# A change to a kernel

A Trainium2 kernel in raw Bass. Each change is traced through the code before it is run; then its result is given, and at the end why.

## The inputs

From the reference program:

~~~python
D_MODEL = 1024
BATCH = 1
SEQ = 512
DEPTH = 1
RET_HEADS = 4
RET_QK_DIM = 128
RET_V_DIM = 256
RET_CHUNK = 128
RET_QK_WIDTH = RET_HEADS * RET_QK_DIM
RET_V_WIDTH = RET_HEADS * RET_V_DIM
ROPE_BASE = 10000.0
SGU_GROUPS = 4
SGU_GROUP_DIM = 256
SGU_CHUNK = 128
SGU_WIDTH = SGU_GROUPS * SGU_GROUP_DIM
IN_WIDTHS = (RET_QK_WIDTH, RET_QK_WIDTH, RET_V_WIDTH, RET_V_WIDTH, SGU_WIDTH, SGU_WIDTH, D_MODEL, D_MODEL)
IN_WIDTH = 7168
IN_SPLITS = (512, 1024, 2048, 3072, 4096, 5120, 6144)
PEER_HEADS = 8
PEER_N_KEYS = 128
PEER_N_EXPERTS = PEER_N_KEYS * PEER_N_KEYS
PEER_KEY_DIM = 256
PEER_HALF = PEER_KEY_DIM // 2
PEER_TOPK = 16
PEER_TOKEN_BLOCK = 128
N_MOD = 6
EPS = 1e-6
_first_inputs = first_inputs
_narrow_inputs = first_inputs
DEPTH_2 = 2
CTX_LEN = 256
GRID_W = 64
BLOCK = 128
WINDOW = 128
NEG_INF = -1e30
H_A = 8
HKV_A = 2
G_A = H_A // HKV_A
HD_A = 64
SCALE_A = HD_A ** -0.5
H_B = 8
Q_LORA = 384
KV_LORA = 256
NOPE_B = 64
ROPE_B = 32
V_B = 64
W_C = 512
def setup_inputs(seed=0):
    out = dict(first_inputs(seed))
    for name, value in second_inputs(seed + 1).items():
        if name != "x":
            out[name + "_2"] = value
    return out
def setup_inputs(seed=0):
    import zlib
    import numpy as np
    out = dict(_drawn_inputs(seed))
    spreads = {}
    factors = {'c_2': 2.751,
     'ctx_2': 42.282,
     'c_ctx_2': 41.87,
     'b_mod_2': 8.0,
     'g_pre_2': 8.0,
     'g_post_2': 8.0,
     'sink_2': 8.0,
     'g_qa_2': 64.0,
     'w_qb_2': 37.139,
     'g_kva_2': 64.0,
     'w_kvb_2': 36.604,
     'conv_w_2': 2.753}
    for name, (base, spread) in spreads.items():
        noise = np.random.default_rng([zlib.crc32(name.encode()), seed]).standard_normal(out[name].shape)
        drawn = base * np.exp(spread * noise) if base else spread * noise
        out[name] = jnp.asarray(drawn.astype(out[name].dtype))
    for name, factor in factors.items():
        out[name] = (out[name] * factor).astype(out[name].dtype)
    return out
~~~

## The kernel

This version passes the check below. Parts that the changes do not touch are left out, as marked.

~~~python
import numpy as np
import concourse.bass as bass
from concourse import mybir
from contextlib import ExitStack
P = 128
D = 1024
T = 512
C = 256
A = T + C
KD = D // P
TX, TA = T // P, A // P
EPS = 1e-6
# ... lines 13 to 17 left out
HA, HDA, HB, NOPE, ROPE, VB = 8, 64, 8, 64, 32, 64
QKB = NOPE + ROPE
QL, KVL = 3, 2
# ... lines 21 to 24 left out
RING = 8
# ... lines 26 to 37 left out
KPT, GES = 8, 8
# ... lines 39 to 82 left out
        self.jobs, self.by_key, self.ranks = [], {}, {"A": 0, "V": 0}
# ... lines 84 to 86 left out
    def chunk(self, key, what, split=True):
# ... lines 88 to 98 left out
    def job(self, key, owner, frees=(), bank=None):
        j = Job()
        j.key, j.owner, j.fill, j.rank = key, owner, len(self.jobs), self.ranks[owner]
        j.bank = j.fill % RING if bank is None else bank
        j.before = self.in_bank.get(j.bank)
        self.in_bank[j.bank] = j
        j.split = min(len(self.splits) - 1 + self.look, self.limit)
        self.ranks[owner] += 1
        self.jobs.append(j)
        assert key not in self.by_key
        self.by_key[key] = j
        for c in frees:
            self.free[self.chunk_at[c]] = j.fill + 1
    def summed(self, key):
        self.summing[self.chunk_at[key]] = len(self.summing) + 1
def units(kind, l):
    out = []
    for heads in ([(h, h + 4) for h in range(4)] if kind == "A" else [(h,) for h in range(HB)]):
        for qb in range(TX):
            lo, hi = (max(qb - 1, 0), min(qb + 2, TX)) if kind == "A" else (0, TX)
# ... lines 119 to 124 left out
def make_plan():
    p = Plan()
    def lin(key, what, owner, n, cols=("x",)):
# ... lines 128 to 131 left out
    def rows(key, what, owner, beside, means=False):
# ... lines 133 to 226 left out
    for l in range(LAYERS):
        upd = l < LAYERS - 1
# ... lines 229 to 272 left out
        def rows_out(kind, us, u):
            _, _, lo, hi = us[u]
# ... lines 275 to 295 left out
        def attend_b():
            us = units("B", l)
            n = len(us) // 2
            for i in range(n + 2):
# ... lines 300 to 305 left out
                if 1 <= i <= n:
                    for u in (2 * i - 2, 2 * i - 1):
                        rows_out("B", us, u)
                if i >= 2:
                    p.job(("Y", "B", l, i - 2), "V")
        def heads(h):
            if h == 0:
                project(0)
            if h + 1 < HB:
                project(h + 1)
            else:
                p.limit = np.inf
        def project(h):
            p.chunk(("hb", l, h), ("hb", l, h), False)
            p.job(("hq", l, h, "x"), "V", [] if upd or h % 2 == 0 else [("hb", l, h)])
# ... lines 321 to 328 stand in the diff
                p.job((("z", b, l), f, c), "A", [(("z", b, l), f)] if c == xc[-1] else [])
        def branch(b):
            for f in range(2, 4):
                z_gate(b, f)
            if b < 2:
                for f in range(4):
# ... lines 335 to 418 left out
class Counts:
    def __init__(self, eng, plan):
        self.eng, self.plan = eng, plan
# ... lines 422 to 425 left out
    def inc(self, sem):
        self.made[sem.name] = self.made.get(sem.name, 0) + 1
        self.last = sem
        return 1
    def own(self):
        return self.last, self.at(self.last, self.made[self.last.name])
    def next(self, sem, n=1):
        self.taken[sem.name] = self.taken.get(sem.name, 0) + n
        return self.at(sem, self.taken[sem.name])
    def filling(self, filled, key):
        return self.at(filled, self.plan.by_key[key].fill + 1)
    def reading(self, sem, key):
        return self.at(sem, self.plan.by_key[key].rank + 1)
# ... lines 439 to 442 left out
        return (v_used, self.plan.summing[c]) if c in self.plan.summing else (filled, self.plan.free[c])
def build(nc, plan, d, out):
# ... lines 445 to 453 left out
    with ctx:
        def sb(name, shape, dt=f32):
            return ctx.enter_context(nc.sbuf_tensor(name, shape, dt))
# ... lines 457 to 461 left out
        mod = sb("mod", [P, 96, 3])
        scl1 = sb("scl1", [P, KD])
        scl2 = sb("scl2", [P, KD])
        pre = sb("pre", [P, LAYERS, 2, KD])
        post = sb("post", [P, LAYERS, 2, KD])
        rt0 = -(-nc.sbuf_base // 32) * 32
# ... lines 468 to 473 stand in the diff
        mv = sb("mv", [P, TX, 2])
        rs = sb("rs", [P, TX])
        warm = sb("warm", [P, 5])
        POOL = 45568
        pool0 = -(-nc.sbuf_base // 32) * 32
        sb("pool", [P, POOL + 8])
        def place(name, at, *dims, dt=f32):
            assert at + int(np.prod(dims)) <= POOL, name
            return nc.alloc_sbuf_tensor_at(name, [P, *dims], dt, offset=pool0 + 4 * at)
        WR = place("WR", 0, SLOTS, KD, P)
        WH, WL = place("WH", 4096, SLOTS, KD, P, dt=f32r), place("WL", 8192, SLOTS, KD, P, dt=f32r)
        X0 = 12288
        bank = [ctx.enter_context(nc.psum_tensor(f"bank{b}", [P, 512], f32)) for b in range(RING)]
        def sem(name):
            return ctx.enter_context(nc.semaphore(name))
        filled = sem("filled")
        act_read, dve_read = sem("act_read"), sem("dve_read")
        act_step, dve_step = sem("act_step"), sem("dve_step")
# ... lines 492 to 525 left out
        kt_ready = sem("kt_ready")
        hot_keys, hot_a, hot_b, hot_last = sem("hot_keys"), sem("hot_a"), sem("hot_b"), sem("hot_last")
        a_ready = sem("a_ready")
        t_full, t_hi, t_split = sem("t_full"), sem("t_hi"), sem("t_split")
        x_kept, x_back = sem("x_kept"), sem("x_back")
        res_ready = sem("res_ready")
# ... lines 532 to 537 stand in the diff
        raw_loaded, raw2_loaded, cs_ready = sem("raw_loaded"), sem("raw2_loaded"), sem("cs_ready")
        cr_ready, ch_high, ch_ready = sem("cr_ready"), sem("ch_high"), sem("ch_ready")
        resc_ready, gated_c, first_back = sem("resc_ready"), sem("gated_c"), sem("first_back")
        sink_in, sink_ready = sem("sink_in"), sem("sink_ready")
        os_ready, os_summed = sem("os_ready"), sem("os_summed")
        part_squared, mean_ready, root_ready = sem("part_squared"), sem("mean_ready"), sem("root_ready")
        out_ready = sem("out_ready")
        block = ctx.enter_context(nc.Block())
        def V(name, k=0, n=1):
            return vec[:, VEC[name] + k:VEC[name] + k + n]
        def col(t, tt):
            return t[:, tt * P:(tt + 1) * P]
        XT = place("XT", X0, KD, T)
# ... lines 551 to 596 left out
        X1 = place("X1", X0 + 4096, KD, T)
        gw = place("gw", F0 + 11264, KD, QUAD)
        Hxh, Hxl = place("Hxh", X0, KD, T, dt=f32r), place("Hxl", X0 + 4096, KD, T, dt=f32r)
        Hch, Hcl = place("Hch", X0 + 8192, KD, C, dt=f32r), place("Hcl", X0 + 10240, KD, C, dt=f32r)
        H2 = {"x": (Hxh, Hxl), "c": (Hch, Hcl)}
        B0 = X0 + 12288
        X2 = place("X2", B0 + 14336, KD, A)
        X2W = place("X2W", B0, KD, A)
        XC0 = place("XC0", B0 + 6144, KD, C)
        Cr, Cs = place("Cr", B0 + 8192, KD, C), place("Cs", B0 + 10240, KD, C)
        R4 = place("R4", B0, 3, T)
        LAT, KR = place("LAT", B0 + 1536, QL + KVL, A), place("KR", B0 + 5376, 1, A)
        SrowB = place("SrowB", B0 + 6144, 3, A)
# ... lines 610 to 615 stand in the diff
        SrowA = place("SrowA", B0 + 5376, 3, A)
        PTA = [place("PTA0", B0, 2, TX + 1, P), place("PTA1", B0 + 7680, 2, TX + 1, P)]
        least, total, esA = (place(n_, B0 + 20736 + 48 * i_, TA, HA) for i_, n_ in enumerate(("least", "total", "esA")))
        firsts = place("firsts", B0 + 20880, 8)
        M4 = place("M4", B0 + 9216, KD, A)
        vA = place("vA", B0 + 15360, TA, P)
        vT = place("vT", B0 + 7680, 1, A)
        kc, vc = tab[:, 3328:3584], tab[:, 3584:3840]
        yT = place("yT", B0, 4, A)
        y2h, y2l = place("y2h", B0 + 3072, 4, A, dt=f32r), place("y2l", B0 + 6144, 4, A, dt=f32r)
        SG, SG2 = place("SG", B0 + 19200, 2, A), place("SG2", B0 + 6144, 2, A)
        C1, ZP = place("C1", B0 + 15360, 2, A), place("ZP", B0 + 16896, 2, A + 4)
# ... lines 628 to 631 left out
        OR, squared = place("OR", B0, TX, D), place("squared", B0 + 4096, 4, TX, 256)
        sumq, mean3 = place("sumq", B0 + 8192, 4, TX), place("mean3", B0 + 8208, TX)
        rootq = place("rootq", B0 + 8216, TX)
        XB = place("XB", B0 + 15360, TX, D)
# ... lines 636 to 638 left out
        Srow = {n_: [t_[:, r, :] for r in range(3)] + [tab[:, 2560:2560 + A]]
                for n_, t_ in (("A", SrowA), ("B", SrowB))}
        PT = {"A": PTA, "B": PTB}
        def lat_sq(j):
            return SrowB[:, j, :] if j < 3 else PTB[1][:, :, :, :].rearrange("p a b c -> p a (b c)")[:, j - 3, :]
        def spread_at(f):
# ... lines 645 to 650 stand in the diff
            return slice(0, T if c == "x" else C)
        def work_c(l):
            return XC0 if l == 0 else X2W[:, :, T:A]
        @block.sync
        def _(sp):
            k = Counts(sp, plan)
            def load(n):
                if n >= SLOTS:
                    if n - SLOTS in plan.split_of:
                        sp.wait_ge(w_split, plan.split_of[n - SLOTS] + 1)
                    elif n - SLOTS in plan.mod_of:
# ... lines 662 to 679 left out
            def store_gates(tt, q):
                tb = (tt * (P // 4) + q) // 4
                sp.wait_ge(act_read, k.reading(act_read, ("g", tt, q)))
# ... lines 683 to 721 left out
            for c in range(2, NK):
# ... lines 723 to 731 left out
                t, part = (c + 4) // KPT, (c + 4) % KPT
                if 2 <= t < NK // KPT and part < GATE_PARTS:
                    load_gates(t, part * NTB // GATE_PARTS, (part + 1) * NTB // GATE_PARTS)
            for n in range(v0 + NK, len(plan.chunks)):
                load(n)
                if n == plan.chunk_at[("vac", 1)] + SLOTS:
                    sp.wait_ge(act_read, k.reading(act_read, ("xrow", KD - 1)))
                    sp.dma_start(rows_dram[:, :, :], XR[:, :, :]).then_inc(x_kept, 16)
            for t in range(TX):
                for half in range(2):
                    sp.wait_ge(out_ready, 2 * t + half + 1)
                    cols = slice(half * D // 2, (half + 1) * D // 2)
                    sp.dma_start(out[:, t, cols], XB[:, t, cols]).then_inc(out_done, 16)
            sp.wait_ge(out_done, 16 * 2 * TX)
        @block.gpsimd
        def _(pool):
# ... lines 748 to 760 left out
            for b in range(NK):
                if hot_in(b):
                    tt, q = hot_in(b)
                    n = tt * (P // 4) + q
                    if q == 0:
                        pool.wait_ge(dve_read, k.reading(dve_read, ("kt", tt)))
# ... lines 767 to 784 left out
        def _(pe):
# ... lines 786 to 794 left out
            def three(a, b):
                return [(a[0], b[0]), (a[1], b[0]), (a[0], b[1])]
            def fill(key, calls):
                before = plan.by_key[key].before
                if before:
                    free = act_read if before.owner == "A" else dve_read
                    pe.wait_ge(free, k.reading(free, before.key))
# ... lines 802 to 805 left out
            def product(key, out_cols, pairs, rows=P, tiles=None, per=1):
                def calls(b):
                    for n, (a, r) in enumerate(pairs):
                        if tiles is not None and n % per == 0:
                            pe.wait_ge(tiles, k.next(tiles))
                        yield nc.tensor.matmul(b[0:rows, out_cols], a, r, start=n == 0, stop=n == len(pairs) - 1)
                fill(key, calls)
            def in_halves(key, chunk, src, cols):
                before = plan.by_key[key].before
                free = act_read if before.owner == "A" else dve_read
                pe.wait_ge(free, k.reading(free, before.key))
# ... lines 817 to 824 left out
            def linear(key, chunk, src, cols, rows=P, tiles=None):
                wh, wl = halves(chunk)
                pairs = []
# ... lines 828 to 830 left out
            def by_tile(parts, src):
                banks = []
                for key, chunk, cols in parts:
                    before = plan.by_key[key].before
                    if before:
                        free = act_read if before.owner == "A" else dve_read
                        pe.wait_ge(free, k.reading(free, before.key))
# ... lines 838 to 847 left out
            def two_chunks(parts, src, cols):
                banks = []
                for key, _ in parts:
                    before = plan.by_key[key].before
                    free = act_read if before.owner == "A" else dve_read
                    pe.wait_ge(free, k.reading(free, before.key))
# ... lines 854 to 864 left out
            def out_rows(l):
                for pair in range(4):
# ... lines 867 to 871 left out
                    for tiles in groups:
                        for t in range(TX):
                            job = plan.by_key[(("wo", l), pair, t)]
                            if tiles[0] == 0:
                                free = act_read if job.before.owner == "A" else dve_read
                                pe.wait_ge(free, k.reading(free, job.before.key))
# ... lines 878 to 890 left out
            def token_rows(key, means=None):
                for pair in range(4):
# ... lines 893 to 898 left out
                    for t in range(TX):
                        pairs = []
# ... lines 901 to 970 left out
            def means():
                pe.wait_ge(act_read, k.reading(act_read, ("y", RET_H - 1, 1)))
# ... lines 973 to 1009 left out
            for f in range(17):
# ... lines 1011 to 1026 left out
                if f:
                    pe.wait_ge(act_read, k.reading(act_read, ("pq", f - 1)))
# ... lines 1029 to 1057 left out
            for c in range(NK):
                wh, wl = halves(("V", c))
                pe.wait_ge(t_split, k.next(t_split))
                for dd in V_ORDER:
                    if c == 0:
                        old = sums[dd].before
                        free = act_read if old.owner == "A" else dve_read
                        pe.wait_ge(free, k.reading(free, old.key))
                    pairs = three((wh[:, dd, :], wl[:, dd, :]), (ah[:, c % 4, :], al[:, c % 4, :]))
# ... lines 1067 to 1074 left out
            def first_sums():
                q = T // QUADS
                both = [plan.by_key[key] for key in (("pre", 0, "x"), ("final",))]
                for job in both:
                    free = act_read if job.before.owner == "A" else dve_read
                    pe.wait_ge(free, k.reading(free, job.before.key))
# ... lines 1081 to 1095 left out
            for l in range(LAYERS):
# ... lines 1097 to 1136 left out
                def values_out():
                    pe.wait_ge(act_read, k.reading(act_read, ("va", l, xc[-1])))
# ... lines 1139 to 1155 left out
                def attend_a():
                    us = units("A", l)
                    n = len(us) // 2
                    for i in range(n + 2):
                        if i < n and us[2 * i][1] == 0:
                            pe.wait_ge(qk_ready, k.next(qk_ready, 1 if i else 2))
                        for u, part in scores_of(us, 2 * i, 2 * i + 1) if i < n else ():
                            h, qb, lo, hi = us[u]
                            p0 = HDA * (h // 4)
                            q, kk = col(qA[p0:p0 + HDA, h % 4, :], qb), kA[p0:p0 + HDA, 0, :]
                            far = kk[:, T:A] if upd else kc[p0:p0 + HDA, :]
                            keys = far if part else kk[:, lo * P:hi * P]
# ... lines 1168 to 1177 left out
                        if i >= 2:
                            j = i - 2
                            lo, hi = us[2 * j][2:]
                            tiles = list(range(lo, hi)) + [TX, TX + 1]
                            pe.wait_ge(act_read, k.reading(act_read, ("T", "A", l, 2 * j + 1, 1 if len(tiles) > 4 else 0)
# ... lines 1183 to 1190 left out
                def project(h):
# ... lines 1192 to 1198 left out
                    for c in ("x", "c") if h % 2 == 0 else ():
                        product(("hk", l, h, c), slice(0, T if c == "x" else C),
                                [(wk[:, j, :], LAT[:, QL + j, xcols(c)]) for j in range(KVL)])
                def attend_b():
                    us = units("B", l)
                    n = len(us) // 2
                    for i in range(n + 2):
                        if i < n and us[2 * i][1] == 0:
                            h = us[2 * i][0]
                            if h == 0:
                                project(0)
                            if h + 1 < HB:
                                project(h + 1)
# ... lines 1212 to 1220 stand in the diff
                            for u in (2 * i - 2, 2 * i - 1):
                                rows_out("B", us, u)
                        if i >= 2:
                            j = i - 2
                            h, qb, lo, hi = us[2 * j]
                            tiles = list(range(lo, hi)) + [TX, TX + 1]
                            pe.wait_ge(act_read, k.reading(act_read, ("T", "B", l, 2 * j + 1, 1 if len(tiles) > 4 else 0)))
# ... lines 1228 to 1249 left out
                def merge(b):
# ... lines 1251 to 1254 left out
                    for f in range(8):
# ... lines 1256 to 1262 left out
                        for c in xc:
                            pairs = []
# ... lines 1265 to 1343 left out
        def _(act):
# ... lines 1345 to 1364 left out
            def filled_at(key):
                ahead(key)
                return k.filling(filled, key)
# ... lines 1368 to 1370 left out
            def out_of(key, dst, src_cols, func=ACT.Copy, rows=P, **kw):
                act.wait_ge(filled, filled_at(key))
# ... lines 1373 to 1375 left out
                act.activation(dst, src, func, **kw).then_inc(act_read, k.inc(act_read))
# ... lines 1377 to 1387 left out
            def shift(x, hi, scale, bias):
                for j in range(KD):
                    act.wait_ge(xr_ready, k.next(xr_ready))
                    act.activation(x[:, j, 0:T], x[:, j, 0:T], ACT.Identity,
                                   scale=scale(j), bias=bias(j)).then_inc(act_step, k.inc(act_step))
                    act.wait_ge(*k.own())
                    act.activation(hi[:, j, :], x[:, j, 0:T], ACT.Copy).then_inc(t_hi, k.inc(t_hi))
# ... lines 1395 to 1402 left out
            def high_tile(dst, src):
                act.activation(dst, src, ACT.Copy).then_inc(t_hi, k.inc(t_hi))
# ... lines 1405 to 1414 left out
            def vectors(j):
                if j >= 2:
                    act.wait_ge(filled, filled_at(("folded", j - 2)))
# ... lines 1418 to 1438 left out
            for f in range(8):
# ... lines 1440 to 1443 left out
                act.wait_ge(filled, filled_at(("qk", f)))
                b = bank[plan.by_key[("qk", f)].bank]
                act.activation(R1[:, f % 2, :], b[:, :], ACT.Copy, scale=by).then_inc(act_step, k.inc(act_step))
                act.activation(G1[0:64, f % 2, :], b[64:P, :], ACT.Copy, scale=by).then_inc(act_step, k.inc(act_step))
# ... lines 1448 to 1484 left out
            act.wait_ge(filled, filled_at(("ret_out", 7, "x")))
# ... lines 1486 to 1512 left out
            for f in range(17):
                for g in (0, 1) if f == 0 else (f + 1,) if f < 15 else ():
                    if g >= 2:
                        act.wait_ge(filled, filled_at(("sc", g - 2)))
# ... lines 1517 to 1527 left out
            def store_gelu(b):
                act.wait_ge(act_read, k.reading(act_read, ("U", b)))
                dma(ge_dram[b, :, :], geU[:, b % 2, :]).then_inc(ge_stored[b % 2], 16)
            def hot_weights(tt, q):
                n = tt * (P // 4) + q
                act.wait_ge(hot_keys, n + 1)
                for t in range(4):
                    c = 4 * q + t
                    hot = hotA[:, n % HOTS, t, :]
                    act.activation(hot, hot, ACT.Copy, scale=KT[:, tt % 2, 2, c:c + 1]).then_inc(hot_a, k.inc(hot_a))
# ... lines 1538 to 1566 left out
            S = plan.split_at
# ... lines 1568 to 1595 left out
            for l in range(LAYERS):
# ... lines 1597 to 1633 left out
                def queries_a():
                    for i, f in enumerate(KEY_FIRST):
                        if i >= 2:
                            ahead(("qa", l, KEY_FIRST[i - 1], xc[-1]))
                            act.wait_ge(qk_ready, (HB + len(KEY_FIRST)) * l + HB + i - 1)
# ... lines 1639 to 1642 left out
                        act.wait_ge(filled, filled_at(key))
                        b, turn = bank[plan.by_key[key].bank], SG[:, i % 2, 0:T]
                        act.activation(R4[:, i % 2, :], b[:, :], ACT.Copy).then_inc(act_step, k.inc(act_step))
                        for at in (0, 64):
                            act.activation(turn[at:at + 32, :], b[at + 32:at + 64, :], ACT.Copy)\
                                .then_inc(act_step, k.inc(act_step))
                        act.activation(turn[96:P, :], b[64:96, :], ACT.Copy).then_inc(act_step, k.inc(act_step))
# ... lines 1650 to 1652 left out
                def rows_out(kind, us, j):
                    if j >= 2:
                        act.wait_ge(filled, filled_at(("Y", kind, l, j - 2)))
# ... lines 1656 to 1664 left out
                def softmax_row(kind, us, u):
                    h, qb, lo, hi = us[u]
                    row = Srow[kind][u % 4][:, 0:(hi - lo) * P + C]
                    act.wait_ge(dve_read, dve_at(("S", kind, l, u, 1)))
                    act.activation(row, row, ACT.Exp, scale=-1.0, bias=least[:, qb, h:h + 1],
                                   accum_out=total[:, qb, h:h + 1]).then_inc(p_ready, k.inc(p_ready))
                def attend_a():
                    us = units("A", l)
                    n = len(us) // 2
                    for i in range(n + 2):
# ... lines 1675 to 1684 left out
                        if i == n:
# ... lines 1686 to 1688 left out
                            act.wait_ge(filled, filled_at(("Y", "A", l, n - 2)))
# ... lines 1690 to 1693 left out
                def project(h):
                    if h >= 2:
                        us = units("B", l)
                        old = max(n for n, u in enumerate(us) if u[0] == h - 2)
                        act.wait_ge(filled, filled_at(("S", "B", l, old, 1)))
                    elif h == 0:
# ... lines 1700 to 1706 stand in the diff
                                       bank[plan.by_key[("hk", l, h, c)].bank][NOPE:2 * NOPE, 0:n_], ACT.Copy)\
# ... lines 1708 to 1714 stand in the diff
                    for i in range(n + 2):
                        if i < n and us[2 * i][1] == 0:
                            if us[2 * i][0] == 0:
                                project(0)
                            if us[2 * i][0] + 1 < HB:
                                project(us[2 * i][0] + 1)
                        if 2 <= i < n:
# ... lines 1722 to 1727 stand in the diff
                            act.wait_ge(filled, filled_at(("Y", "B", l, n - 2)))
                        if i >= n:
                            z_gate(1, i - n)
                        if i == n:
                            rows_out("B", us, n - 1)
                def z_gate(b, f):
                    for c in xc:
                        out_of((("z", b, l), f, c), yT[:, f, xcols(c)], slice(0, T if c == "x" else C), ACT.Silu)
# ... lines 1736 to 1807 left out
                act.wait_ge(filled, filled_at(("gate", 2, l, 7, xc[-1])))
# ... lines 1809 to 1816 left out
                def projected(key, f, c, last):
                    n_ = T if c == "x" else C
                    act.wait_ge(filled, filled_at(key))
# ... lines 1820 to 1830 left out
                for pair in range(4) if not upd else ():
                    for t in range(TX):
                        key = (("wo", l), pair, t)
                        act.wait_ge(filled, filled_at(key))
# ... lines 1835 to 1870 left out
        def _(dve):
# ... lines 1872 to 1874 left out
            def low(n):
# ... lines 1876 to 1878 left out
                v.tensor_tensor(WL[:, n % SLOTS, :, :].rearrange("p a b -> p (a b)"),
                                WR[:, plan.splits[n] % SLOTS, :, :].rearrange("p a b -> p (a b)"),
                                WH[:, n % SLOTS, :, :].rearrange("p a b -> p (a b)").bitcast(f32),
                                ALU.subtract).then_inc(w_split, k.inc(w_split))
# ... lines 1883 to 1920 left out
            def bank_of(key):
                ahead(key)
                dve.wait_ge(filled, k.filling(filled, key))
                j = plan.by_key[key]
                assert j.owner == "V" and k.made.get(dve_read.name, 0) == j.rank, key
                return bank[j.bank]
            def low_tile(dst, src, hi):
                dve.wait_ge(t_hi, k.next(t_hi))
                v.tensor_tensor(dst, src, hi.bitcast(f32), ALU.subtract).then_inc(t_split, k.inc(t_split))
# ... lines 1930 to 1936 left out
            def biased(lo, hi):
                dve.wait_ge(mod_used, hi - MODS0)
# ... lines 1939 to 1944 left out
            def inverted(key, r_, w):
                dve.wait_ge(act_read, act_at(key))
                v.reciprocal(r_[:, 0:w // QUADS], r_[:, 0:w // QUADS]).then_inc(norm_ready, k.inc(norm_ready))
            def spread_norm(key, r_, w):
# ... lines 1949 to 1953 left out
                dve.wait_ge(act_read, act_at((*key, "to", SPREAD[1])))
# ... lines 1955 to 1960 left out
            def lowered_x(l, j):
                dve.wait_ge(t_hi, k.next(t_hi))
                v1(Hxl[:, j, :], X2W[:, j, 0:T], mod[:, 48 + 24 * l + j, 1:2], Hxh[:, j, :].bitcast(f32),
                   ALU.add, ALU.subtract).then_inc(h_ready, k.inc(h_ready))
# ... lines 1965 to 1968 left out
            def lowered_c(l, j):
                dve.wait_ge(ch_high, k.next(ch_high))
                v1(Hcl[:, j, :], work_c(l)[:, j, :], mod[:, 48 + 24 * l + j, 2:3], Hch[:, j, :].bitcast(f32),
                   ALU.add, ALU.subtract).then_inc(ch_ready, k.inc(ch_ready))
# ... lines 1973 to 2015 left out
            for f in range(8):
# ... lines 2017 to 2021 left out
                done = keys_ready if f == 7 else turned
# ... lines 2023 to 2043 left out
            for t in range(TX):
                done = ln_row if t == TX - 1 else dve_step
# ... lines 2046 to 2061 left out
            for h in range(RET_H):
                b = bank_of(("spread", h))
                for e in range(2):
                    f = 2 * h + e
                    done = dve_read if e else dve_step
# ... lines 2067 to 2133 left out
            def first_choice(i):
# ... lines 2135 to 2137 left out
                for tt in EARLY:
                    t_, n_ = tops[tt]
# ... lines 2140 to 2142 left out
                for tt in EARLY:
                    t_, n_ = tops[tt]
# ... lines 2145 to 2150 left out
                for tt in EARLY:
                    t_, n_ = tops[tt]
# ... lines 2153 to 2161 left out
            def choose(tt):
# ... lines 2163 to 2220 left out
                yield v1(cb, cb, float(4 - NC1 // 4), ca, ALU.add, ALU.subtract).then_inc(dve_step, k.inc(dve_step))
# ... lines 2222 to 2234 left out
                yield v.tensor_tensor(cb, cb, kk1, ALU.subtract).then_inc(dve_step, k.inc(dve_step))
# ... lines 2236 to 2255 left out
            def gates(done):
# ... lines 2257 to 2261 left out
                v.tensor_tensor(gg, gg, gsum[:, 0, 8:16].unsqueeze(2).to_broadcast([P, PH, PK]), ALU.mult)\
                    .then_inc(done, k.inc(done))
# ... lines 2264 to 2289 left out
            def hots(tt, q):
                n = tt * (P // 4) + q
                if q == 0:
                    dve.wait_ge(dve_read, k.reading(dve_read, ("kt", tt)))
# ... lines 2294 to 2342 left out
            S = plan.split_at
# ... lines 2344 to 2379 left out
            for l in range(LAYERS):
# ... lines 2381 to 2396 left out
                def queries_a():
                    for i, f in enumerate(KEY_FIRST):
                        dst = qA[:, f, :] if f < 4 else kA[:, 0, :]
                        tmp = SG[:, i % 2, 0:T]
                        dve.wait_ge(act_read, act_at(("qa", l, f, "x")))
# ... lines 2402 to 2405 left out
                        v.tensor_tensor(dst[:, 0:T], dst[:, 0:T], tmp, ALU.add).then_inc(qk_ready, k.inc(qk_ready))
                def attend_a():
                    us = units("A", l)
                    n = len(us) // 2
                    for i in range(n + 2):
# ... lines 2411 to 2413 left out
                        for u, part in scores_of(us, 2 * i, 2 * i + 1) if i < n else ():
                            h, qb, lo, hi = us[u]
# ... lines 2416 to 2421 left out
                            if part and nl:
                                dve.wait_ge(dve_read, k.reading(dve_read, ("S", "A", l, u, 0)))
                                bound = firsts[:, u % 8:u % 8 + 1]
                            v.tensor_tensor_reduce(Srow["A"][u % 4][:, at:at + n_], b[:, 0:n_], add, -HDA ** -0.5, bound,
                                                   ALU.add, ALU.min,
                                                   least[:, qb, h:h + 1] if part else firsts[:, u % 8:u % 8 + 1])\
# ... lines 2428 to 2433 left out
                        if i >= 2:
                            h, qb, _, _ = us[2 * (i - 2)]
# ... lines 2436 to 2443 left out
                                 total[:, 0:w // P, :].rearrange("p q (s f) -> p q s f", s=2))\
                        .then_inc(dve_step, k.inc(dve_step))
                def project(h):
                    b = bank_of(("hq", l, h, "x"))
                    if h >= 2:
                        us = units("B", l)
# ... lines 2450 to 2468 stand in the diff
                            if us[2 * i][0] + 1 < HB:
                                project(us[2 * i][0] + 1)
                        if 2 <= i < n:
                            u = 2 * i - 3
                            dve.wait_ge(filled, k.filling(filled, ("T", "B", l, u, 1 if us[u][3] - us[u][2] > 2 else 0)))
                        for u, part in scores_of(us, 2 * i, 2 * i + 1) if i < n else ():
                            h, qb, lo, hi = us[u]
                            nl = (hi - lo) * P
                            at, n_ = (nl, C) if part else (0, nl)
                            b = bank_of(("S", "B", l, u, part))
                            bound = -NEG
                            if part and nl:
                                dve.wait_ge(dve_read, k.reading(dve_read, ("S", "B", l, u, 0)))
                                bound = firsts[:, u % 8:u % 8 + 1]
                            v.tensor_tensor_reduce(Srow["B"][u % 4][:, at:at + n_], b[:, 0:n_],
                                                   band[:, P:P + 1].to_broadcast([P, n_]), -QKB ** -0.5, bound,
                                                   ALU.add, ALU.min,
                                                   least[:, qb, h:h + 1] if part else firsts[:, u % 8:u % 8 + 1])\
                                .then_inc(dve_read, k.inc(dve_read))
                        if i >= 2:
                            h = us[2 * (i - 2)][0]
                            b = bank_of(("Y", "B", l, i - 2))
                            for s in range(2):
                                qb = us[2 * (i - 2) + s][1]
                                done = dve_read if s else dve_step
                                v.tensor_copy(YT[VB * (h % 2):VB * (h % 2 + 1), h // 2, qb * P:(qb + 1) * P],
                                              b[VB * s:VB * (s + 1), 0:P]).then_inc(done, k.inc(done))
                    dve.wait_ge(p_ready, k.next(p_ready, 2 * n))
                    v.reciprocal(inv[:, 0:w // P, :], total[:, 0:w // P, :]).then_inc(dve_step, k.inc(dve_step))
                def sum_low(c, j):
                    hi, lo = H2[c]
                    low_tile(lo[:, j, :], M4[:, j, xcols(c)], hi[:, j, :])
                def merge(b):
                    for f in range(8):
# ... lines 2503 to 2507 left out
                        for c in xc:
                            n_ = T if c == "x" else C
                            dve.wait_ge(act_read, act_at(("gate", b, l, f, c)))
# ... lines 2511 to 2515 left out
                            else:
                                t_ = rt[:, xcols(c)] if f % 2 else rk[:, xcols(c)]
                                v.tensor_tensor(t_, p_, s_, ALU.mult).then_inc(dve_read, k.inc(dve_read))
                                dve.wait_ge(*k.own())
                                done = dve_step if b < 2 else gated if c == "x" else gated_c
                                v.tensor_tensor(m_, m_, t_, ALU.add).then_inc(done, k.inc(done))
# ... lines 2522 to 2526 left out
                def branch(b):
# ... lines 2528 to 2530 left out
                    for f in range(4):
                        dve.wait_ge(act_read, act_at((("z", b, l), f, xc[-1])))
# ... lines 2533 to 2535 left out
                        for c in xc:
                            n_ = T if c == "x" else C
                            v.tensor_tensor(yT[:, f, xcols(c)], bank_of(("yt", b, l, f, c))[:, 0:n_],
                                            yT[:, f, xcols(c)], ALU.mult).then_inc(dve_read, k.inc(dve_read))
# ... lines 2540 to 2569 left out
                for f in range(4):
# ... lines 2571 to 2575 left out
                    for c, z0, n_ in spans:
                        dve.wait_ge(act_read, act_at(("cc", l, f, c)))
                        v.tensor_tensor(z[:, z0:z0 + n_], bank_of(("uc", l, f, c))[:, 0:n_],
                                        C1[:, f % 2, xcols(c)], ALU.mult).then_inc(dve_read, k.inc(dve_read))
# ... lines 2580 to 2595 left out
                    for c, _, n_ in spans:
                        dve.wait_ge(act_read, act_at(("zc", l, f, c)))
                        done = c_ready if c == xc[-1] else dve_step
                        v.tensor_tensor(y[:, xcols(c)], y[:, xcols(c)], C2[:, f % 2, xcols(c)], ALU.mult)\
                            .then_inc(done, k.inc(done))
# ... lines 2601 to 2606 left out
                def squares_added(key, f, c):
                    ahead(key)
                    if 1 <= f < KD - 1:
                        dve.wait_ge(os_ready, k.next(os_ready, 2 if f == 1 else 1))
                        done = os_summed if f == KD - 2 else dve_step
                        if f > 1:
                            dve.wait_ge(*added[c])
                        v.tensor_tensor(OS[:, 0, xcols(c)], OS[:, 0, xcols(c)], OS[:, f, xcols(c)], ALU.add)\
                            .then_inc(done, k.inc(done))
                        added[c] = k.own()
                def residual(f, c, done):
# ... lines 2618 to 2620 left out
                    v.tensor_tensor(X2[:, f, xcols(c)], X2[:, f, xcols(c)], OF[:, f, xcols(c)], ALU.add)\
                        .then_inc(done, k.inc(done))
# ... lines 2623 to 2627 left out
                for pair in range(4) if not upd else ():
                    for t in range(TX):
                        b = bank_of((("wo", l), pair, t))
                        dve.wait_ge(part_squared, k.next(part_squared))
                        cols = slice(pair * 256, (pair + 1) * 256)
                        v.tensor_tensor(OR[:, t, cols], b[:, 0:256], post_row[:, cols], ALU.mult)\
                            .then_inc(dve_read, k.inc(dve_read))
                        if pair == 3:
# ... lines 2636 to 2642 left out
                            for half in range(2):
                                cols = slice(half * D // 2, (half + 1) * D // 2)
# ... lines 2645 to 2767 left out
    plan = make_plan()
# ... lines 2769 to 2804 left out
~~~

## The check

Each version is built for the chip and then run in the instruction-level simulator with its race detector on. The run must end, and the outputs must be finite and agree with the reference within bounds. A version can fail by a data race, a semaphore race, a deadlock, NaN or inf, wrong values, a read of memory that it has not written, or a refusal by the build. The simulator fills memory that was never written with NaN and refuses most reads of bytes that still belong to an earlier tile. The race detector takes semaphore waits and drains, with what follows from them, as order. Queue order serves between TensorE's matmuls and transposes, except in the row-tile case below; on another engine it does not order a compute instruction's write after an earlier compute instruction's read, whatever the distance. It also counts as data races, when nothing orders them, two engines on one PSUM bank and 32-partition quadrant, reads included; two matmuls from different row tiles of one tiling mode into one bank and quadrant; and two Pool instructions in which different Q7 cores both read or both write the same 16 partitions, the cores being counted from each operand's start partition. A wait on an engine's compute instruction covers its earlier compute instructions. Most reads of SBUF or PSUM bytes last written under another tensor's name are refused, padding included.

## Change 1, to the kernel above

~~~diff
--- before.py
+++ after.py
@@ -321,8 +321,8 @@
             if upd:
                 p.job(("hq", l, h, "c"), "A", [] if h % 2 == 0 else [("hb", l, h)])
             if h % 2 == 0:
-                p.job(("hk", l, h, "x"), "A")
-                p.job(("hk", l, h, "c"), "A", [("hb", l, h)])
+                p.job(("hk", l, h, "x"), "A" if upd else "V")
+                p.job(("hk", l, h, "c"), "A" if upd else "V", [("hb", l, h)])
         def z_gate(b, f):
             p.chunk((("z", b, l), f), ("za", l, f) if b == 0 else ("in2", l, IN_AT["zb"], f))
             for c in xc:
@@ -468,6 +468,7 @@
         rt = sb("rt", [P, A])
         rk = sb("rk", [P, A])
         cond = nc.alloc_sbuf_tensor_at("cond", [P, D], f32, offset=rt0 + 4 * T)
+        rt_high = nc.alloc_sbuf_tensor_at("rt_high", [P, A], f32r, offset=rt0)
         tab = sb("tab", [P, 4096])
         nsink = sb("nsink", [P, 16])
         inv = sb("inv", [P, TA, 8])
@@ -532,6 +533,7 @@
         inv_ready = sem("inv_ready")
         qk_ready, kx_ready = sem("qk_ready"), sem("kx_ready")
         kr_ready = sem("kr_ready")
+        key_highs, query_full, query_high = sem("key_highs"), sem("query_full"), sem("query_high")
         p_ready = sem("p_ready")
         lat_ready = sem("lat_ready")
         c_ready = sem("c_ready")
@@ -610,6 +612,9 @@
         PTB = [place("PTB0", B0, 2, TA, P), place("PTB1", B0 + 8448, 2, TA, P)]
         QH, KH = place("QH", B0 + 9984, 2, A), place("KH", B0 + 11520, 2, A)
         KH2 = place("KH2", B0 + 19200, 2, A)
+        KHh = [place("KHh", B0 + 11520, 2, A, dt=f32r), place("KH2h", B0 + 19200, 2, A, dt=f32r)]
+        KHl, QHh = place("KHl", X0 + 8192, 4, A, dt=f32r), place("QHh", X0 + 11264, 2, T, dt=f32r)
+        QHl = place("QHl", B0 + 9984, 2, A, dt=f32r)
         vB = place("vB", B0 + 13056, TA, 512)
         YT = place("YT", B0 + 16128, 4, A)
         qA, kA = place("qA", B0 + 1536, 4, A), place("kA", B0 + 4608, 1, A)
@@ -645,6 +650,10 @@
             return (SG, SG2)[f // 2][:, f % 2, :]
         def keys_of(h):
             return (KH, KH2)[h % 4 // 2][:, h % 2, :]
+        def high_keys_of(h):
+            return KHh[h % 4 // 2][:, h % 2, :]
+        def first_query(us, i):
+            return 2 * i < len(us) and us[2 * i][1] == 0 and us[2 * i][0] + 1 < HB
         def xcols(c):
             return slice(0, T) if c == "x" else slice(T, A)
         def own_cols(c):
@@ -1212,9 +1221,13 @@
                             pe.wait_ge(qk_ready, k.next(qk_ready))
                         for u, part in scores_of(us, 2 * i, 2 * i + 1) if i < n else ():
                             h, qb, lo, hi = us[u]
-                            q, kk = col(QH[0:QKB, h % 2, :], qb), keys_of(h)[0:QKB, :]
-                            keys = kk[:, T:A] if part else kk[:, lo * P:hi * P]
-                            product(("S", "B", l, u, part), slice(0, C if part else (hi - lo) * P), [(q, keys)])
+                            cols = slice(T, A) if part else slice(lo * P, hi * P)
+                            if upd:
+                                pairs = [(col(QH[0:QKB, h % 2, :], qb), keys_of(h)[0:QKB, cols])]
+                            else:
+                                pairs = three([col(q[0:QKB, h % 2, :], qb) for q in (QHh, QHl)],
+                                              [kk[0:QKB, cols] for kk in (high_keys_of(h), KHl[:, h % 4, :])])
+                            product(("S", "B", l, u, part), slice(0, cols.stop - cols.start), pairs)
                         if i >= n:
                             z_gate(1, i - n)
                         if 1 <= i <= n:
@@ -1700,7 +1713,19 @@
                         act.wait_ge(kx_ready, k.next(kx_ready))
                     if upd:
                         out_of(("hq", l, h, "c"), QH[0:QKB, h % 2, T:A], slice(0, C), rows=QKB)
-                    for c in ("x", "c") if h % 2 == 0 else ():
+                    for c in ("x", "c") if h % 2 == 0 and not upd else ():
+                        n_ = T if c == "x" else C
+                        act.wait_ge(filled, filled_at(("hk", l, h, c)))
+                        b = bank[plan.by_key[("hk", l, h, c)].bank]
+                        if h:
+                            act.wait_ge(qk_ready, (HB + 5) * l + h)
+                        act.activation(rt_high[NOPE:2 * NOPE, xcols(c)], b[NOPE:2 * NOPE, 0:n_], ACT.Copy)\
+                            .then_inc(act_step, k.inc(act_step))
+                        act.activation(high_keys_of(h + 1)[0:NOPE, xcols(c)], b[NOPE:2 * NOPE, 0:n_], ACT.Copy)\
+                            .then_inc(act_step, k.inc(act_step))
+                        act.activation(high_keys_of(h)[0:NOPE, xcols(c)], b[0:NOPE, 0:n_], ACT.Copy)\
+                            .then_inc(key_highs, k.inc(key_highs))
+                    for c in ("x", "c") if h % 2 == 0 and upd else ():
                         n_ = T if c == "x" else C
                         act.wait_ge(filled, filled_at(("hk", l, h, c)))
                         act.activation(keys_of(h + 1)[0:NOPE, xcols(c)],
@@ -1708,7 +1733,15 @@
                             .then_inc(act_step, k.inc(act_step))
                         act.wait_ge(*k.own())
                         out_of(("hk", l, h, c), keys_of(h)[0:NOPE, xcols(c)], slice(0, n_), rows=NOPE)
-                    act.activation(keys_of(h)[NOPE:QKB, :], KR[NOPE:QKB, 0, :], ACT.Copy).then_inc(kr_ready, k.inc(kr_ready))
+                    if h < 4:
+                        kk = keys_of(h) if upd else high_keys_of(h)
+                        act.activation(kk[NOPE:QKB, :], KR[NOPE:QKB, 0, :], ACT.Copy).then_inc(kr_ready, k.inc(kr_ready))
+                    if h == 0 and not upd:
+                        query_highs(h)
+                def query_highs(h):
+                    act.wait_ge(query_full, k.next(query_full))
+                    act.activation(QHh[0:QKB, h % 2, :], QH[0:QKB, h % 2, 0:T], ACT.Copy)\
+                        .then_inc(query_high, k.inc(query_high))
                 def attend_b():
                     us = units("B", l)
                     n = len(us) // 2
@@ -1722,6 +1755,8 @@
                             rows_out("B", us, i - 1)
                         for u in (2 * i, 2 * i + 1) if i < n else ():
                             softmax_row("B", us, u)
+                        if first_query(us, i) and not upd:
+                            query_highs(us[2 * i][0] + 1)
                         if i == 1:
                             rows_out("B", us, 0)
                         if i == n:
@@ -2450,19 +2485,48 @@
                         old = max(n for n, u in enumerate(us) if u[0] == h - 2)
                         dve.wait_ge(filled, k.filling(filled, ("S", "B", l, old, 1)))
                     t_ = rt if h % 2 else rk
+                    if h % 2 and not upd:
+                        dve.wait_ge(*k.own())
                     v.tensor_tensor(QH[0:QKB, h % 2, 0:T], b[0:QKB, :], cosB[0:QKB, :], ALU.mult)\
                         .then_inc(dve_step, k.inc(dve_step))
                     v.tensor_tensor(t_[NOPE:QKB, 0:T], b[QKB:P, :], sinB[QKB:P, :], ALU.mult)\
                         .then_inc(dve_read, k.inc(dve_read))
                     dve.wait_ge(*k.own())
-                    dve.wait_ge(kr_ready, k.next(kr_ready))
+                    if upd and h < 4:
+                        dve.wait_ge(kr_ready, k.next(kr_ready))
+                    elif upd:
+                        key = ("hq", l, h, "c") if h % 2 else ("hk", l, h, "c")
+                        dve.wait_ge(act_read, k.reading(act_read, key))
                     q_ = QH[NOPE:QKB, h % 2, 0:T]
-                    v.tensor_tensor(q_, q_, t_[NOPE:QKB, 0:T], ALU.add)\
-                        .then_inc(qk_ready, k.inc(qk_ready))
+                    done = qk_ready if upd else query_full
+                    v.tensor_tensor(q_, q_, t_[NOPE:QKB, 0:T], ALU.add).then_inc(done, k.inc(done))
+                    for c in ("x", "c") if h % 2 == 0 and not upd else ():
+                        n_ = T if c == "x" else C
+                        b = bank_of(("hk", l, h, c))
+                        dve.wait_ge(key_highs, k.next(key_highs))
+                        v.tensor_tensor(KHl[0:NOPE, (h + 1) % 4, xcols(c)], b[NOPE:2 * NOPE, 0:n_],
+                                        rt_high[NOPE:2 * NOPE, xcols(c)].bitcast(f32), ALU.subtract)\
+                            .then_inc(dve_step, k.inc(dve_step))
+                        v.tensor_tensor(KHl[0:NOPE, h % 4, xcols(c)], b[0:NOPE, 0:n_],
+                                        high_keys_of(h)[0:NOPE, xcols(c)].bitcast(f32), ALU.subtract)\
+                            .then_inc(dve_read, k.inc(dve_read))
+                    if h < 4 and not upd:
+                        dve.wait_ge(kr_ready, k.next(kr_ready))
+                        v.tensor_tensor(KHl[NOPE:QKB, h % 4, :], KR[NOPE:QKB, 0, :],
+                                        high_keys_of(h)[NOPE:QKB, :].bitcast(f32), ALU.subtract)\
+                            .then_inc(dve_step, k.inc(dve_step))
+                    if h == 0 and not upd:
+                        query_lows(h)
+                def query_lows(h):
+                    dve.wait_ge(query_high, k.next(query_high))
+                    v.tensor_tensor(QHl[0:QKB, h % 2, 0:T], QH[0:QKB, h % 2, 0:T], QHh[0:QKB, h % 2, :].bitcast(f32),
+                                    ALU.subtract).then_inc(qk_ready, k.inc(qk_ready))
                 def attend_b():
                     us = units("B", l)
                     n = len(us) // 2
                     for i in range(n + 2):
+                        if i and first_query(us, i - 1) and not upd:
+                            query_lows(us[2 * i - 2][0] + 1)
                         if i < n and us[2 * i][1] == 0:
                             if us[2 * i][0] == 0:
                                 project(0)
~~~

### Trace

1. Hunks in order.
- Plan: when `not upd` (l=1), the `hk` jobs pass from owner "A" to "V".
- `rt_high`, an f32r alias of `rt` at `rt0`.
- Semaphores `key_highs`, `query_full`, `query_high`.
- `KHh` (f32r aliases of `KH`, `KH2`), `KHl` at X0+8192, `QHh` at X0+11264, `QHl` (f32r alias of `QH`).
- Helpers `high_keys_of`, `first_query`.
- TensorE: l=1 scores use `three` on high and low halves.
- ScalarE `project`: l=1 copies highs out of the `hk` bank; the rope copy now runs only for h<4 in both layers; `query_highs` is new.
- ScalarE `attend_b` calls `query_highs`.
- VectorE `project`: new waits, `KHl` lows, `query_lows`; `attend_b` calls it.

2. Space. `KHl` is 4×768=3072 words, X0+8192 to X0+11264. `QHh` is 2×512=1024 words, X0+11264 to X0+12288=B0. Both fit, and together they cover exactly `Hch` and `Hcl` (X0+8192 to X0+12288). `rt_high` is [P,768], the size of `rt`. Nothing grows.

3. Does `KHl` or `QHh` overwrite `Hch`/`Hcl` while TensorE still reads them in l=1? The first `KHl` write follows `bank_of(("hk", l, 0, c))`, a wait on a TensorE fill. That fill reads `LAT[:, QL + j, xcols(c)]`, which comes from the earlier projections of H. The first `QHh` write follows `query_full`, which follows `bank_of(("hq", l, 0, "x"))`. Earlier TensorE reads are covered by those waits. Whether `Hch` is read after B attention in l=1 lies in left-out lines.

4. Layer 0, rope rows. `keys_of(h)` is `(KH, KH2)[h % 4 // 2][:, h % 2, :]`, four slots. Rows 64:96 are written for h=0..3 and reused by h=4..7 with the same `KR`. The nope copies write only `0:NOPE`, so the rope rows survive. `kr_ready` gets 4 increments and 4 `k.next` per layer on both sides. For h≥4 VectorE waits on `act_read` of ("hq",l,h,"c") for odd h or ("hk",l,h,"c") for even h. Both are "A" jobs when `upd`, and each is ScalarE's last write of `project(h)`. `qk_ready` still implies the keys and context queries are ready.

5. Counts in l=1. ScalarE's `query_highs` runs for h=0, then at i=0,2,…,12 (us[2i][1]==0 at even i, head i/2) for h=1..7: 8 calls. VectorE's `query_lows` runs for 0, then at i=1,3,…,13 for 1..7: 8 calls. `query_full` has 8 increments, `key_highs` 4 heads×2=8 on each side. `qk_ready` keeps 8 B increments.
The wait `(HB + 5) * l + h`: the passing line `(HB + len(KEY_FIRST)) * l + HB + i - 1` shows that B's eight increments precede A's within a layer, and `f < 4 else kA` gives five A items. So 13+h is `query_lows(h-1)` of layer 1, for h=2,4,6.

6. Deadlock? ScalarE at i=2 runs `project(2)` and waits for `qk_ready`≥15, which is `query_lows(1)`. VectorE issues that at i=1 and needs `query_highs(1)`, ScalarE's i=0, which needs `query_full` from VectorE's `project(1)` at i=0. All lie earlier. TensorE at i=2 runs `project(2)`, then waits for the same count. A ring reuse of an `hk` bank lies 8 jobs later, beyond the three jobs of one `project`. No cycle forms in the printed lines.

7. Two engines on the `hk` bank. ScalarE reads quadrants 2,3 twice, then 0,1, with `key_highs` on the third activation. VectorE does `dve.wait_ge(key_highs, k.next(key_highs))` before either read, and a wait on a compute instruction covers earlier compute instructions of that engine. "x" and "c" are separate jobs in separate banks. TensorE refills after `dve_read`, raised on the second subtract, which covers the first and, through `key_highs`, ScalarE. VectorE raises `dve_read` once for hq, then x, then c, in plan order, so the rank assert holds.

8. `rt` against `rt_high`. ScalarE writes `rt_high[64:128]` at even h. The previous accesses on VectorE are its `project(h-1)` write and read of `rt[64:96, 0:T]` and its `project(h-2)` reads of `rt_high`. `query_lows(h-1)` comes after all of them on VectorE, and the wait at 13+h covers them. In the other direction, odd h writes `t_ = rt` after the subtract that read `rt_high`. `if h % 2 and not upd: dve.wait_ge(*k.own())` waits on VectorE's last instruction, which closes that. Names: `rt_high[64:128]` is written for x and c under its own name before each read; `rt[64:96]` is rewritten as `rt` before the add. For h=0 there is no `qk_ready` wait. ScalarE does `act.wait_ge(kx_ready, …)` first; whether that VectorE increment follows the last use of `rt` and `cond` is in left-out lines.

9. `QH` against `QHl`. `query_lows` reads `QH` and writes the same bytes as `QHl` in place, after `query_high`, so ScalarE's read of `QH` is finished. Its read of `QH` follows VectorE's own add through `query_full` → ScalarE → `query_high`. TensorE reads `QHl[0:96, h%2, 0:T]` only. `project(h+2)` rewrites the bytes as `QH` after `filled` of ("S","B",l,old,1) for head h, and TensorE had waited on `qk_ready`, so that write is ordered too. The context columns of `QH` are untouched in l=1.

10. `QHh` slot reuse. `query_highs(h)` overwrites slot h%2. ScalarE's `project(h)` waited on the last scores of head h-2, and those followed `query_lows(h-2)`. Both old readers are done.

11. Key slots. At h=2, ScalarE writes slots 2 and 3, which is `KH2h`; head 1 reads `KHh` slot 1, a different tensor. At h=4 slots 0,1 are rewritten after the wait on head 2's last scores, which covers heads 0,1 and VectorE's old reads. VectorE's `KHl` writes have the same wait on `filled`. Rope rows: `high_keys_of(h)[64:96]` is written for h<4, read by VectorE after `kr_ready`, and the `KHl` rope low precedes `query_lows(h)`, whose `qk_ready` covers it. `KH2h` lies on `SG`; the first write at h=2 follows 13+2, late on VectorE.

12. Legality and values. Each subtract has one PSUM input and one SBUF input on matching partitions (64:128 with `rt_high`, 0:64 with `high_keys_of`). The rope subtract has both SBUF inputs starting at 64, and `query_lows` both at 0. The first subtract writes 0:64 from 64:128; 64-partition shifts of this kind on VectorE appear in the `YT` copy at `b[VB * s:…]` into `YT[VB * (h % 2):…]`. Activation to an f32r tile and subtract into f32r are the forms of `high_tile` and `low_tile`. All matmul operands are f32r with 96 rows. `three` gives qh·kh + ql·kh + qh·kl, dropping only the low×low term. Slot h+1 takes rows 64:128 for both high and low, so they pair correctly. The column count for part 1 is A−T=256=C.

13. Weighing. No printed line yields a certain fault: counts match, aliases are rewritten under their names, and the PSUM readers are serialised. The riskiest new access is ScalarE's write of `rt_high`, closed for h≥2 by `act.wait_ge(qk_ready, (HB + 5) * l + h)` and on the return by `dve.wait_ge(*k.own())`. The h=0 write and the overlap with `Hch`/`Hcl` rest partly on left-out lines, so a data race is the possible fault, a stale-name read next. The forecast is a pass.

Verdict before the run: it passes the check (chance of passing: 66 in 100).

### Result

The version passed the check. It also gave the right result on a Trainium2 chip.

## Why change 1 passed

A near version failed with a data race:

~~~text
RaceCondition: Single-core race (core 0)
WRITE(rt) without proper synchronization with prior op READ(rt_high_50) which is DVE instruction #2932, but this WRITE is only synchronized with DVE instructions through #2931.
Prior Instruction I-36261 : DVE TensorTensor wait:S[key_highs]>=1 out=[dt.float32r@KHl_141_set+768:[[3072, 64], [1, 512]]] in=[dt.float32@bank1_set+32768:[[512, 64], [1, 512]], dt.float32@rt_high_50_set+49152:[[768, 64], [1, 512]]] op=AluOpType.subtract  update:S[dve_step]++1
[cut]
~~~

From that version to this one:

~~~diff
--- before.py
+++ after.py
@@ -2486,4 +2486,6 @@
                         dve.wait_ge(filled, k.filling(filled, ("S", "B", l, old, 1)))
                     t_ = rt if h % 2 else rk
+                    if h % 2 and not upd:
+                        dve.wait_ge(*k.own())
                     v.tensor_tensor(QH[0:QKB, h % 2, 0:T], b[0:QKB, :], cosB[0:QKB, :], ALU.mult)\
                         .then_inc(dve_step, k.inc(dve_step))
~~~

The weakest place is `rt_high`, an f32r alias on the bytes of `rt`. For even h of the last layer VectorE reads `rt_high[NOPE:2 * NOPE, xcols(c)]`; `project(h + 1)` then writes `t_[NOPE:QKB, 0:T]` with `t_ = rt`, over rows 64:96 of those bytes.

The rule comes from the check, and the message applies it: a VectorE write needs a semaphore wait covering an earlier VectorE read of the same bytes, or an explicit drain between them; queue order does not count. `if h % 2 and not upd: dve.wait_ge(*k.own())` supplies it. Before `project(1)` the last VectorE instruction is `query_lows(0)`, and a wait on it covers the earlier subtracts.

The near version lacks these two lines. I-36261 is the first subtract for h=0, c="x": it waits on `key_highs`>=1, writes `KHl` at +768 (slot 1) and reads `rt_high` at +49152 (64×768, partition 64), 512 columns. The write is likely the `sinB` product of `project(1)`. Instruction #2931 is likely the add raising `query_full`, known through the `query_high` wait.

The `rt` write also stands in the original kernel. There, from h = 3 on, its earlier reader in `project` was the add of head h-2, covered by `dve.wait_ge(*k.own())` in `project(h - 1)`.

The Trainium skill, "VectorE: DVE Perf Modes", measures stale same-engine read-after-write and does not cover write-after-read. The near version on a chip: not run.

The trace in hindsight. Step 8 decided it: it traced `rt` against `rt_high` in both directions and named `dve.wait_ge(*k.own())`, the line whose absence gives the near version's race. 

Step 3 (`Hch`/`Hcl` under `KHl` and `QHh`) and the h=0 case of step 8 rested on left-out lines; the run reported no race and no stale-name read at either. The trip indices of steps 5 and 6 assumed four units per head from the partly printed `units`, and the run ended without deadlock. Step 12 closed legality by likeness to `YT`, `high_tile` and `low_tile`; the build accepted the operands.

To carry over. When a change puts a second tensor name on a scratch buffer's bytes and adds reads through it, find the next write under the old name, including one on the same engine, and check that a semaphore wait, or for reads on the same engine an explicit drain, covers the new reads before it.
